# A change to a kernel

A Trainium2 kernel in Tile. Each change is traced through the code before it is run; then its result is given, and at the end why.

## The inputs

From the reference program:

~~~python
D_MODEL = 1024
BATCH = 1
SEQ = 1024
DEPTH = 1
SSM_GROUP = 16
SSM_GROUPS = D_MODEL // 32
SSM_WIDTH = SSM_GROUP * SSM_GROUPS
SSM_STATE = 64
DT_MIN = 1e-3
DT_MAX = 1e-1
FOX_HEAD_DIM = 64
FOX_HEADS = D_MODEL // 128
FOX_WIDTH = FOX_HEADS * FOX_HEAD_DIM
Q_BLOCK = 128
MEM_LEN = 256
MEM_HEADS = 4
MEM_HEAD_DIM = 128
MEM_WIDTH = MEM_HEADS * MEM_HEAD_DIM
FFN_HIDDEN = -(-8 * D_MODEL // (3 * 256)) * 256
N_BRANCHES = 2
RMS_EPS = 1e-6
SPLIT_Q = SSM_WIDTH
SPLIT_K = SPLIT_Q + FOX_WIDTH
SPLIT_V = SPLIT_K + FOX_WIDTH
SPLIT_F = SPLIT_V + FOX_WIDTH
SPLIT_G = SPLIT_F + FOX_HEADS
IN_WIDTH = SPLIT_G + N_BRANCHES * D_MODEL
kernel_name = "hybrid_s5_fox_gated_block"
~~~

The reference program's inputs, by name, type and shape:

~~~text
x: float32 [1, 1024, 1024]
mem: float32 [1, 256, 1024]
norm_mix: float32 [1, 1024]
w_in: float32 [1, 1024, 4104]
b_forget: float32 [1, 8]
lam_re: float32 [1, 32, 64]
lam_im: float32 [1, 32, 64]
log_dt: float32 [1, 32]
b_re: float32 [1, 32, 64, 16]
b_im: float32 [1, 32, 64, 16]
c_re: float32 [1, 32, 16, 64]
c_im: float32 [1, 32, 16, 64]
d_skip: float32 [1, 512]
w_glu: float32 [1, 512, 2048]
w_fox_o: float32 [1, 512, 1024]
w_mix_out: float32 [1, 1024, 1024]
norm_mem_q: float32 [1, 1024]
norm_mem_kv: float32 [1, 1024]
w_mem_q: float32 [1, 1024, 512]
w_mem_kv: float32 [1, 1024, 1024]
w_mem_o: float32 [1, 512, 1024]
norm_ffn: float32 [1, 1024]
w_ffn_in: float32 [1, 1024, 5632]
w_ffn_out: float32 [1, 2816, 1024]
norm_final: float32 [1024]
~~~

## The kernel

This version passes the check below. Parts that the changes do not touch are left out, as marked.

~~~python
from collections import namedtuple
from contextlib import ExitStack
import concourse.bass as bass
import concourse.tile as tile
from concourse import mybir
from concourse.masks import make_identity
from concourse._compat import with_exitstack
F32 = mybir.dt.float32
F32R = mybir.dt.float32r
I32 = mybir.dt.int32
BF16 = mybir.dt.bfloat16
AF = mybir.ActivationFunctionType
# ... lines 13 to 16 left out
P = 128
D = 1024
L = 1024
NT = 8
GRP = 32
NH = 8
DH = 64
# ... lines 24 to 27 left out
SLOT = 1040
WSLOT = 1088
NEG = -1.0e30
PSLOT = (0, 0, 1, 2, 3, 3, 4, 5, 5, 6, 7, 8, 9, 10, 10, 11)
# ... lines 32 to 47 stand in the diff
LN2_HI = 0.693359375
LN2_LO = -2.12194440e-4
INV_2PI = 0.15915494309189535
TWO_PI_1 = 6.28125
TWO_PI_2 = 1.934051513671875e-3
TWO_PI_3 = 6.283185307179586 - TWO_PI_1 - TWO_PI_2
MULT = [*range(1, 9), *range(0, 128, 8), *range(0, 1024, 128)]
# ... lines 55 to 57 left out
def f32(ap):
    return ap.bitcast(F32)
# ... lines 60 to 63 left out
class Act:
    def __init__(self, pool, tag, bufs, nk, n, kg=2, name="a", lazy=False):
        self.kg, self.width = kg, D // kg
        def mk(s, k, h):
            return pool.tile([P, D], F32R, tag=tag, bufs=bufs, name=f"{name}{s}{k}_{h}") \
                .rearrange("p (k c) -> p k c", k=kg)
        def half(h):
            for k in range(nk // kg):
                for s, t in (("h", self.hi), ("l", self.lo)):
                    t[k][h] = mk(s, k, h)
        n_h = n // self.width
        self.hi, self.lo = [[[None] * n_h for _ in range(nk // kg)] for _ in range(2)]
        self.half = half
# ... lines 77 to 88 left out
def weave(main, side, lead=0):
# ... lines 90 to 96 left out
class Shared:
    def __init__(self, pool):
        self.pool = pool
    def tmp(self, name, dt=F32):
        return self.pool.tile([P, D], dt, tag="tmp", bufs=6, name=name)
    def half(self, name, dt=F32):
        return self.pool.tile([P, 512], dt, tag="half", bufs=8, name=name)
class Block:
    BANKS = {"mm": 3, "sc": 2, "pv": 2, "misc": 1}
    def __init__(self, ctx, tc):
        self.tc, self.nc = tc, tc.nc
        nc = self.nc
        self.V, self.A, self.G, self.T, self.S = nc.vector, nc.scalar, nc.gpsimd, nc.tensor, nc.sync
        self.const = ctx.enter_context(tc.tile_pool(name="const", bufs=1))
        self.small = ctx.enter_context(tc.tile_pool(name="small", bufs=3))
        self.wpool = ctx.enter_context(tc.tile_pool(name="wpool", bufs=4))
        self.dram = ctx.enter_context(tc.tile_pool(name="dram", bufs=1, space=DRAM))
# ... lines 114 to 120 left out
    def bank(self, tag=None):
        if tag is None:
            self.nbank = (self.nbank + 1) % 5
            tag = ("mm", "sc", "mm", "sc", "mm")[self.nbank]
        return self.psum.tile([P, 512], F32, tag=tag, bufs=self.BANKS[tag], name=tag)
    def wload(self, src, pool_lo=False):
        cols = src.shape[-1]
        raw = self.wpool.tile([P, SLOT], F32, tag="raw", bufs=2, name="raw")
        self.S.dma_start(raw[:, :cols], src)
        hi = self.wpool.tile([P, WSLOT], F32R, tag="whi", name="whi")
        lo = self.wpool.tile([P, WSLOT], F32R, tag="wlo", name="wlo")
        self.split(hi[:, :cols], lo[:, :cols], raw[:, :cols], pool_lo)
        return hi, lo
    def wblock(self, src, nk, pool_lo=False):
# ... lines 135 to 145 left out
    def split(self, hi, lo, src, pool_lo=False):
        self.A.copy(hi, src)
        (self.G if pool_lo else self.V).tensor_sub(lo, src, f32(hi))
# ... lines 149 to 152 left out
        return self.rsqrt(ss, parts=2)
    def rsqrt(self, ms, parts=1):
# ... lines 155 to 167 left out
        V = self.V
        v, m, ri = [self.small.tile([P, 1], dt, name=s) for s, dt in (("fv", F32), ("fm", F32), ("fr", I32))]
        r = f32(ri)
        V.tensor_scalar(out=v, in0=a, scalar1=b, scalar2=None, op0=ALU.add)
        V.tensor_scalar(out=ri, in0=v.bitcast(I32), scalar1=-0.5, scalar2=RSQRT_BITS, op0=ALU.mult, op1=ALU.add)
        V.tensor_scalar(out=m, in0=v, scalar1=-0.5, scalar2=None, op0=ALU.mult)
# ... lines 174 to 181 left out
    def norm_scale(self, xs, src, r, gb, pool=False):
# ... lines 183 to 205 left out
        V = self.V
        xc, k, r, p = [tile_(s) for s in ("xc", "k", "r", "p")]
        V.tensor_scalar(out=xc, in0=X, scalar1=-87.0, scalar2=88.0, op0=ALU.max, op1=ALU.min)
        V.tensor_scalar(out=k, in0=xc, scalar1=INV_LN2, scalar2=MAGIC, op0=ALU.mult, op1=ALU.add)
        V.tensor_scalar(out=k, in0=k, scalar1=-MAGIC, scalar2=None, op0=ALU.add)
        V.scalar_tensor_tensor(out=r, in0=k, scalar=-LN2_HI, in1=xc, op0=ALU.mult, op1=ALU.add)
        V.scalar_tensor_tensor(out=r, in0=k, scalar=-LN2_LO, in1=r, op0=ALU.mult, op1=ALU.add)
        V.tensor_scalar(out=p, in0=r, scalar1=EXP_C[0], scalar2=None, op0=ALU.mult)
# ... lines 214 to 216 left out
        V.tensor_scalar(out=ib, in0=k, scalar1=127.0, scalar2=8388608.0, op0=ALU.add, op1=ALU.mult)
        return p, f32(ib)
    def sincos(self, pool, tmp_pool, X, n, tag):
        V = self.V
# ... lines 221 to 223 left out
        V.tensor_scalar(out=k, in0=X, scalar1=INV_2PI, scalar2=MAGIC, op0=ALU.mult, op1=ALU.add)
        V.tensor_scalar(out=k, in0=k, scalar1=-MAGIC, scalar2=None, op0=ALU.add)
        V.scalar_tensor_tensor(out=h, in0=k, scalar=-TWO_PI_1, in1=X, op0=ALU.mult, op1=ALU.add)
        V.scalar_tensor_tensor(out=h, in0=k, scalar=-TWO_PI_2, in1=h, op0=ALU.mult, op1=ALU.add)
        V.scalar_tensor_tensor(out=h, in0=k, scalar=-TWO_PI_3, in1=h, op0=ALU.mult, op1=ALU.add)
        V.tensor_scalar(out=h, in0=h, scalar1=0.5, scalar2=None, op0=ALU.mult)
        V.tensor_mul(h2, h, h)
        V.tensor_scalar(out=s, in0=h2, scalar1=SIN_C[0], scalar2=None, op0=ALU.mult)
        for a in SIN_C[1:]:
            V.scalar_tensor_tensor(out=s, in0=s, scalar=a, in1=h2, op0=ALU.add, op1=ALU.mult)
        V.scalar_tensor_tensor(out=s, in0=s, scalar=1.0, in1=h, op0=ALU.add, op1=ALU.mult)
        V.tensor_scalar(out=c, in0=h2, scalar1=COS_C[0], scalar2=None, op0=ALU.mult)
# ... lines 236 to 238 left out
        V.scalar_tensor_tensor(out=sn, in0=c, scalar=1.0, in1=s, op0=ALU.add, op1=ALU.mult)
        V.tensor_scalar(out=sn, in0=sn, scalar1=2.0, scalar2=None, op0=ALU.mult)
        V.tensor_mul(cs, s, s)
        V.tensor_scalar(out=cs, in0=cs, scalar1=-2.0, scalar2=1.0, op0=ALU.mult, op1=ALU.add)
        return sn, cs, s
@with_exitstack
def hybrid_block_kernel(ctx: ExitStack, tc: tile.TileContext, x, mem, norm_in, w_u, w_qk, w_v, w_gate, b_forget,
                        ssm_par, w_glu, w_fox_o, w_mix_out, norm_mem_q, w_mem_q, w_mem_kv, w_mem_o,
                        norm_ffn, w_ffn_in, w_ffn_out, norm_final, out):
    B = Block(ctx, tc)
    nc, V, A, G, T, S = B.nc, B.V, B.A, B.G, B.T, B.S
# ... lines 250 to 254 left out
    y_d = B.dram.tile([4, 8, 16, 8, P], F32, name="y_d")
    yo_d = B.dram.tile([2, 8, P, D], F32, name="yo_d")
    gate_d = B.dram.tile([2 * D, L], F32, name="gate_d")
    att_d = B.dram.tile([2, NH * DH, L], F32, name="att_d")
    cum_d = B.dram.tile([NH, 2, L], F32, name="cum_d")
    rd_d = B.dram.tile([NH, L], F32, name="rd_d")
    kv_d = B.dram.tile([4, P, D], F32, name="kv_d")
    ms_d = B.dram.tile([8, 2, P, D], F32, name="ms_d")
    f_d = B.dram.tile([2, 8, P, D], F32, name="f_d")
    big = ctx.enter_context(tc.tile_pool(name="big", bufs=16))
    uT = Act(big, "big", 16, 8, L, name="u")
    with tc.tile_pool(name="ssm", bufs=1) as sp:
        s5 = S5(B, sp, ssm_par)
        with tc.tile_pool(name="xin", bufs=1) as xp:
            stage_in(B, xp, s5, x, mem, norm_in, w_u, w_mem_kv, uT, u_d, kv_d)
        with tc.tile_pool(name="qp", bufs=1, reuse_waits="tile") as qp:
            stage_ssm(B, s5, qp, uT, w_gate, gate_d, u_d, y_d, yo_d, w_ffn_in, f_d)
    sh = Shared(ctx.enter_context(tc.tile_pool(name="sh", bufs=1, reuse_waits="tile")))
# ... lines 273 to 279 stand in the diff
def stage_in(B, xp, s5, x, mem, norm_in, w_u, w_mem_kv, uT, u_d, kv_d):
    V, A, T, S, small = B.V, B.A, B.T, B.S, B.small
    junk = xp.tile([P, D], BF16, name="junk")
    mT = Act(xp, "mT", 4, 8, ML, kg=4, name="m")
    tiles, ss, rs, raw, w, ps, us, kv = {}, {}, {}, {}, {}, {}, [], []
    names = {"m": -2, "n": -1, **{str(t): t for t in range(NT)}}
    gain = xp.tile([P, 16], F32, name="gain")
    def fetch(t):
        tiles[t] = xp.tile([P, D], F32, tag="xt", bufs=8, name="xt")
        S.dma_start(tiles[t], mem[(t + 2) * P:(t + 3) * P, :] if t < 0 else x[t * P:(t + 1) * P, :])
# ... lines 290 to 311 left out
    def evac(h, k):
        b, low = ps.pop(("t", h, k)), []
        for i in range(1 if h >= 0 else 2):
            kk, n, g0 = (k, 512, 8) if h >= 0 else (2 * k + i, ML, 0)
            hi, lo = uT.rhs(kk, h) if h >= 0 else mT.rhs(kk, 0)
            src, g = b[:, i * n:(i + 1) * n], gain[:, g0 + kk:g0 + kk + 1]
            A.activation(hi, src, AF.Copy, scale=g)
            low.append((lo, src, g, hi))
        for lo, src, g, hi in low:
            V.scalar_tensor_tensor(out=lo, in0=src, scalar=g, in1=f32(hi), op0=ALU.mult, op1=ALU.subtract)
    def spread():
        b = B.bank("misc")
        for t in range(2):
            row = xp.tile([P, P], F32, tag="rr", bufs=2, name="rr")
            V.tensor_scalar(out=row, in0=B.ident, scalar1=0.0, scalar2=rs[-1][:, t:t + 1], op0=ALU.mult, op1=ALU.add)
            T.transpose(b[:, t * P:(t + 1) * P], row, B.ident)
        rs["m"] = xp.tile([P, ML], F32, name="rm")
        A.copy(rs["m"], b[:, :ML])
    def wget(i):
        raw[i] = xp.tile([P, D], F32, tag="raw", bufs=2, name="rawx") if i % 4 > 1 else \
            B.wpool.tile([P, SLOT], F32, tag="raw", bufs=2, name="raw")[:, :D]
# ... lines 333 to 376 left out
    def ssm_out(q, h):
        if h == 0:
            us.append(xp.tile([P, D], F32, tag="kv", bufs=4, name="us"))
# ... lines 380 to 384 left out
    half = lambda a: (-1 if a[0] == "m" else int(a[0]), int(a[1]))
# ... lines 386 to 394 left out
        for step in steps.split():
            acts[step[0]](step[1:])
    first, rest = ORDER_IN.split("|")
# ... lines 398 to 400 left out
    B.tc.no_sync_barrier()
    take(rest)
def ffn_operands(B, pool, w_ffn_in, f_d, j):
    V, S = B.V, B.S
    r = {}
    def fetch():
        for i in range(2):
            r[i] = pool.tile([P, D], F32, name=f"fr{i}")
            S.dma_start(r[i], w_ffn_in[j, i])
    def put(n, src):
        st = pool.tile([P, D], F32R, tag="fst", bufs=2, name="fst")
        B.split(st[:, :512], st[:, 512:], src)
        S.dma_start(f_d[j, n], f32(st))
    def step(n):
        b11, b21, b12, b22 = [r[i][:, o:o + 512] for i in range(2) for o in (0, 512)]
        for d, a in {5: ((b11, b12),), 6: ((b11, b22),), 4: ((b21, b11),), 7: ((b12, b22),)}.get(n, ()):
# ... lines 417 to 439 stand in the diff
        elif n == 6:
# ... lines 441 to 448 stand in the diff
    w, gs = {}, {}
    def gate(j, h):
        if h == 0:
            w[j] = B.wblock(w_gate[j], 8)
        ps = B.bank()
        B.gemm_t(ps, *w[j], uT, h, 8)
        if h == 0:
            gs[j] = qp.tile([P, D], F32, tag="gs", bufs=2, name="gs")
        done = A.activation(by_step(gs[j], h), columns_of(ps), AF.Sigmoid).ins
        if h == 1:
            A.dma_start(gate_d[j * P:(j + 1) * P, :], gs.pop(j))
        return done
    gates = [lambda j=j, h=h: gate(j, h) for j in range(16) for h in range(2)]
    s5.weights(0)
    todo = {}
    for q in range(4):
        todo[4 + 7 * q] = [lambda q=q: s5.turn_weights(q)]
# ... lines 466 to 472 stand in the diff
            g()
        if i in EXTRA:
            with B.tc.issue_after(done):
# ... lines 476 to 483 stand in the diff
        w[p] = sh.tmp("wm1"), sh.tmp("wm2")
        for i in range(2):
            B.S.dma_start(w[p][i], w_mix_out[2 * p + i])
    def sums(p, part):
        w1, w2 = w[p]
        b11, b12, b21, b22 = w1[:, :512], w1[:, 512:], w2[:, :512], w2[:, 512:]
        for n, o, i in ((5, b11, b12), (7, b12, b22), (6, b22, b11), (4, b21, b22))[2 * part:2 * part + 2]:
            B.V.tensor_add(o, o, i)
            B.S.dma_start(ms_d[n, p // 2][:, 512 * (p % 2):512 * (p % 2) + 512], o)
    return [[lambda p=p: fetch(p) for p in range(4)], [lambda p=p, i=i: sums(p, i) for p in range(4) for i in range(2)]]
def stage_tail(B, big, s2, sh, x, glu, att_d, gate_d, kv_d, w_fox_o, w_mix_out, ms_d, f_d, g_cols, w_mem_q, w_mem_o, g_ffn,
               w_ffn_in, w_ffn_out, g_fin, out):
    nc, V, A, G, T, S, small, ident = B.nc, B.V, B.A, B.G, B.T, B.S, B.small, B.ident
    NS2 = 16
    def bslot(dt=F32, name="b"):
        return big.tile([P, D], dt, tag="big", name=name)
    def slot(dt=F32, name="t"):
        return s2.tile([P, D], dt, tag="t", bufs=NS2, name=name)
    tmp = sh.tmp
    def load(src, name):
        t_ = sh.half(name)
        S.dma_start(t_, src)
        return t_
    fox, sgs, ops, todo = {}, {}, {}, []
    aT = Act(s2, "t", NS2, 4, L, name="at")
    fraw, gbs = {}, {}
    def att_load(k):
        for h in range(2):
# ... lines 512 to 518 stand in the diff
            [B.wpool.tile([P, WSLOT], F32R, tag=tag, name=tag)[:, :D] for tag in ("whi", "wlo")]
        B.split(*pair, fraw.pop(p))
        fox[p] = [t_.rearrange("p (k c) -> p k c", k=4) for t_ in pair]
    def fox_gates(j):
        gbs[j] = [load(gate_d[D + j * P:D + (j + 1) * P, 512 * h:512 * h + 512], "gb") for h in range(2)]
    def fox_half(j, h):
        fh, fl = fox[j // 2]
        o = (j % 2) * P
        if h == 0:
            sgs[j] = glu.out.pop(j)
        po = B.bank(("misc", "sc")[h])
        B.gemm_t(po, fh[:, :, o:o + P], fl[:, :, o:o + P], aT, h, 4)
        gb = gbs[j][h]
        V.tensor_mul(gb, gb, po)
        V.tensor_add(sgs[j][:, 512 * h:512 * h + 512], sgs[j][:, 512 * h:512 * h + 512], gb)
# ... lines 534 to 642 stand in the diff
            if n > 3:
                S.dma_start(raw, ms_d[n, q])
            else:
                for i in range(2):
                    S.dma_start(raw[:, 512 * i:512 * i + 512],
                                w_mix_out[2 * (2 * q + i) + (n > 1)][:, 512 * (n > 2):512 * (n > 2) + 512])
            hl = [B.wpool.tile([P, WSLOT], F32R, tag=t_, name=t_)[:, :D] for t_ in ("whi", "wlo")]
# ... lines 650 to 655 stand in the diff
        ps = msets[n in (2, 7, 4)][i]
        gi = slice(i * P, (i + 1) * P)
        for k, (l_, r_) in enumerate(((hi, wh), (hi, wl), (lo, wh))):
            T.matmul(ps, l_[:, gi], r_, start=(n < 3 or n == 7) and p == 0 and k == 0, stop=p == 3 and k == 2,
                     skip_group_check=True)
    def mix_add(n, i):
        t, c, op = {1: (4, 0, ALU.add), 2: (4, 0, ALU.add), 6: (0, 0, ALU.add), 7: (0, 1, ALU.subtract),
                    5: (0, 1, ALU.subtract), 4: (0, 0, ALU.add), 3: (4, 1, ALU.subtract)}[n]
        h = H[t + i][:, 512 * c:512 * c + 512]
        V.tensor_tensor(out=h, in0=h, in1=msets[n in (2, 7, 4)][i], op=op)
    xss = {}
    gcol = s2.tile([P, 8], F32, name="gcol")
    S.dma_start(gcol, g_cols)
    def norm_rows(t):
        xs = xss[t] = bslot(name="xs")
        V.tensor_scalar(out=xs, in0=H[t], scalar1=B.rstd(H[t]), scalar2=None, op0=ALU.mult)
    def norm_cols(half, k):
        ps = B.bank(("misc", "pv", "pv")[k % 3])
        for i in range(4):
            T.transpose(ps[:, i * P:(i + 1) * P], xss[4 * half + i][:, k * P:(k + 1) * P], ident)
        g = gcol[:, k:k + 1]
# ... lines 677 to 683 stand in the diff
        residual(4 + i)
    for m, n in enumerate(MORDER[:5]):
        for p in range(4):
            for i in range(4):
                mix(n, p, i)
            drain(3)
        for i in range(4):
            if n == 2:
                residual(i)
            mix_add(n, i)
        mix_weights(MORDER[m + 2])
    wq = []
    u2.half(0)
    steps = [(n, i) for n in (4, 3) for i in range(4)]
    for m, (n, i) in enumerate(steps):
# ... lines 699 to 724 left out
    sc = float(DH * 2) ** -0.5
# ... lines 726 to 737 left out
        V.tensor_reduce(out=mx, in_=ps.rearrange("p (h k) -> p h k", h=2), axis=AX.X, op=ALU.max)
        V.tensor_scalar(out=mx, in0=mx, scalar1=-sc, scalar2=None, op0=ALU.mult)
# ... lines 740 to 777 left out
    steps = [(hf, b, tt) for hf in range(2) for b in range(2) for tt in range(4)]
# ... lines 779 to 799 left out
    def put(name, mk, i, src, neg=False):
        hi_, lo_ = blocks(name, mk)
        for kk in range(2):
            sv = src[:, kk * 256:(kk + 1) * 256].rearrange("p (k c) -> p k c", k=2)
            hi, lo = [a[kk][:, :, i * P:(i + 1) * P] for a in (hi_, lo_)]
            if neg:
                A.activation(hi, sv, AF.Copy, scale=-1.0)
                V.scalar_tensor_tensor(out=lo, in0=sv, scalar=-1.0, in1=f32(hi), op0=ALU.mult, op1=ALU.subtract)
            else:
                B.split(hi, lo, sv)
# ... lines 810 to 824 left out
        a11, a12, s1n, a22 = xa[:, :512], xa[:, 512:], sx[:, :512], sx[:, 512:]
# ... lines 826 to 829 left out
        V.scalar_tensor_tensor(out=a12, in0=a11, scalar=-1.0, in1=a12, op0=ALU.mult, op1=ALU.subtract)
# ... lines 831 to 842 left out
        raws[j] = B.wpool.tile([P, SLOT], F32, tag="raw", bufs=2, name="raw")[:, :D], tmp("rawb")
# ... lines 844 to 847 left out
        t_ = mk(F32R, f"wr{n}")
# ... lines 849 to 855 left out
        ra, rb = raws[j]
# ... lines 857 to 860 left out
        ra, rb = raws[j]
# ... lines 862 to 874 left out
        ra, rb = raws.pop(j)
# ... lines 876 to 881 left out
        hi, lo = comb[(None, "A11", "A12", "S4", "A22", "S1", "S2", "S3")[n]]
# ... lines 883 to 905 left out
        V.scalar_tensor_tensor(out=c1, in0=c1, scalar=-1.0, in1=b3, op0=ALU.mult, op1=ALU.subtract)
# ... lines 907 to 910 left out
        V.scalar_tensor_tensor(out=g[:, :512], in0=b1, scalar=-1.0, in1=a0, op0=ALU.mult, op1=ALU.mult)
        prod(j, 4, b3, False)
        add = V.tensor_add(a1, a1, b3)
# ... lines 914 to 922 left out
    def gated(p):
        ge, go = gs.pop(2 * p), gs.pop(2 * p + 1)
        a11, a21, a12, a22 = ge[:, :512], ge[:, 512:], go[:, :512], go[:, 512:]
        s24, s3 = slot(name="s24"), sh.half("s3")
        for n, a_ in ((1, a11), (2, a12), (4, a22)):
            S.dma_start(c_d[n, p], a_)
        V.tensor_sub(s3, a11, a21)
        V.tensor_sub(a21, a22, a21)
        V.scalar_tensor_tensor(out=s24[:, :512], in0=a21, scalar=-1.0, in1=a11, op0=ALU.mult, op1=ALU.subtract)
        V.scalar_tensor_tensor(out=s24[:, 512:], in0=s24[:, :512], scalar=-1.0, in1=a12, op0=ALU.mult,
                               op1=ALU.subtract)
        for n, a_ in ((7, s3), (5, a21), (6, s24[:, :512]), (3, s24[:, 512:])):
            S.dma_start(c_d[n, p], a_)
# ... lines 936 to 960 left out
    for n, mk in ((6, ring("whi")), (7, slot), (5, ring("wlo"))):
# ... lines 962 to 965 left out
    for n, mk in ((6, ring("whi")), (7, slot), (5, ring("wlo"))):
# ... lines 967 to 1012 left out
        hi, lo = ops[m]
# ... lines 1014 to 1022 left out
        V.tensor_tensor(out=h, in0=h, in1=sets[n in (2, 7, 4)][i], op=op)
# ... lines 1024 to 1026 left out
    def finish(t):
        r = B.rsqrt(ssq[:, 2 * t:2 * t + 2], parts=2)
        for c in range(2):
            cs = slice(512 * c, 512 * c + 512)
            V.scalar_tensor_tensor(out=Hf[t][:, cs], in0=Hf[t][:, cs], scalar=r, in1=gfin[:, cs], op0=ALU.mult,
                                   op1=ALU.mult)
            S.dma_start(out[t][:, cs], Hf[t][:, cs])
# ... lines 1034 to 1044 left out
    sets.append([B.bank(t_) for t_ in ("mm", "mm", "pv", "pv")])
# ... lines 1046 to 1067 left out
        raw = B.wpool.tile([P, SLOT], F32, tag="raw", bufs=2, name="hg")
# ... lines 1069 to 1072 left out
        src = Hf[t][:, cs] if cs is h0 else hg[t]
# ... lines 1074 to 1089 left out
    V.tensor_scalar(out=part, in0=ssq[:, 6:7], scalar1=EPS, scalar2=None, op0=ALU.add)
# ... lines 1091 to 1113 left out
class Glu:
    def __init__(self, B, sh, big, yo_d, w_glu, gate_d):
        self.B, self.sh, self.big, self.yo_d, self.w_glu, self.gate_d = B, sh, big, yo_d, w_glu, gate_d
# ... lines 1117 to 1122 left out
    def load(self, j):
        self.fetch(j)
        self.split(j, (1, 2, None, 3))
    def fetch(self, j):
        self.raw[j] = self.B.wpool.tile([P, SLOT], F32, tag="raw", bufs=2, name="raw")[:, :D]
        self.B.S.dma_start(self.raw[j], self.w_glu[j])
    def gates(self, j):
        self.ga[j] = [self.sh.half("ga") for _ in range(2)]
        for h, ga in enumerate(self.ga[j]):
            self.B.S.dma_start(ga, self.gate_d[j * P:(j + 1) * P, 512 * h:512 * h + 512])
    def split(self, j, names, pool_lo=False):
        pair = [self.B.wpool.tile([P, WSLOT], F32R, tag=t, name=t)[:, :D] for t in ("whi", "wlo")]
        self.B.split(*pair, self.raw[j], pool_lo)
        for i, n in enumerate(names):
            self.w[j, n] = [t[:, 256 * i:256 * i + 256].rearrange("p (k c) -> p k c", k=2) for t in pair]
    def sums(self, j):
        G = self.B.G
        b11, b21, b12, b22 = [self.raw[j][:, 256 * i:256 * i + 256] for i in range(4)]
        for d, a in ((b21, b22), (b11, b12), (b12, b22), (b21, b11), (b22, b11)):
            G.tensor_add(d, d, a)
    def rest(self, j):
        self.split(j, (5, 4, 7, 6), POOL_LO)
        del self.raw[j]
    def prod(self, j, n, ps, first):
        wh, wl = self.w.pop((j, n))
        for k in range(2):
            hi, lo = self.y[n, k]
# ... lines 1150 to 1152 left out
    def steps(self, j):
# ... lines 1154 to 1164 left out
        def p6():
            self.prod(j, 6, ev[j, 1], False)
            B.A.copy(self.out[j][:, 512:], ev[j, 1])
        def p7():
            ev[j, 3] = B.bank("mm" if early else "pv")
            self.prod(j, 7, ev[j, 3], True)
        def p5():
            if early:
                t = self.sh.tmp("gv")
                self.val[j] = t[:, :512], t[:, 512:]
            else:
                self.val[j] = [self.sh.half("gv") for _ in range(2)]
            v = self.val[j][1]
            self.prod(j, 5, ev[j, 1], False)
            B.A.copy(v, ev[j, 1])
            B.V.scalar_tensor_tensor(out=v, in0=v, scalar=-1.0, in1=ev[j, 3], op0=ALU.mult, op1=ALU.subtract)
        def p3():
            self.prod(j, 3, ev[j, 1], False)
            self.mark = B.A.activation(self.val[j][0], ev.pop((j, 1)), AF.Copy, scale=-1.0).ins
        def p4():
# ... lines 1185 to 1190 stand in the diff
    def gate(self, j):
        self.B.A.activation(self.out[j], self.out[j], AF.Sigmoid)
    def gated(self, j):
        for h, v in enumerate(self.val.pop(j)):
            cs = slice(512 * h, 512 * h + 512)
            self.B.V.tensor_mul(self.out[j][:, cs], self.out[j][:, cs], v)
class S5:
    def __init__(self, B, sp, par):
        self.B, self.sp, self.raw = B, sp, par
    def load(self):
        raw = self.sp.tile([P, 1584 + len(MULT)], F32, name="par")
        self.B.S.dma_start(raw, self.raw)
        v3 = lambda o: raw[:, o:o + 256].rearrange("p (j n) -> p j n", j=16)
        self.par = raw[:, 0:48]
        self.cT, self.braw = [v3(48), v3(304)], [v3(560), v3(816)]
        self.dm = raw[:, 1072:1584].rearrange("p (g m) -> p g m", g=GRP)
        self.mult = raw[:, 1584:]
    def prepare(self, xp):
        B, sp, cT, bb, par = self.B, self.sp, self.cT, self.braw, self.par
        V, A, G = B.V, B.A, B.G
# ... lines 1211 to 1234 left out
        sn, cs, sh = [t_.rearrange("p (j k) -> p j k", j=16)
# ... lines 1236 to 1283 left out
    def slot(self, name, bufs=1):
        return self.qp.tile([P, D], F32, tag=name, bufs=bufs, name=name)
    def weights(self, q):
        B, t2 = self.B, self.t2
        V, A, G = B.V, B.A, B.G
# ... lines 1289 to 1331 left out
    def turn_weights(self, q):
        B = self.B
        V, A, G, T, S = B.V, B.A, B.G, B.T, B.S
# ... lines 1335 to 1354 left out
    def states(self, q, u_d):
        B, t2 = self.B, self.t2
        V, A, G, T, S = B.V, B.A, B.G, B.T, B.S
# ... lines 1358 to 1394 left out
    def out(self, q):
        B = self.B
        Tt, xg, Gm, St = self.use
        self.yf = self.qp.tile([P, D], F32, name="yf")
        for b in range(2):
            ps = B.bank("pv")
# ... lines 1401 to 1406 left out
    def store(self, q, y_d):
        self.B.S.dma_start(y_d[q].rearrange("t m g c -> (t m) (g c)"), self.yf)
Projection = namedtuple("Projection", "load parts evac")
class Fox:
# ... lines 1411 to 1417 stand in the diff
                   for _ in range(4)]
        self.vl = [fp.tile([P, D], F32R, tag="vlo", bufs=4, name="vlo").rearrange("p (k c) -> p k c", k=2)
                   for _ in range(4)]
        for v_ in self.vh:
            G.memset(f32(v_[:, :, :, 64:65]), 1.0)
        self.fl = self.sh.half("fl")[:, :NT * NH].rearrange("p (t h) -> p t h", t=NT)
        self.bfb = fp.tile([P, NH], F32, name="bfb")
        B.S.dma_start(self.bfb, self.b_forget.partition_broadcast(P))
        wv = [B.wblock(self.w_v[kk], 2) for kk in range(4)]
        for f in fetches[:2]:
            f()
        for b, (c0, n) in ((1, (256, 264)), (0, (0, 256))):
            for t in range(NT):
                ps = B.bank()
# ... lines 1432 to 1435 left out
                src = ps[:, :256].rearrange("p (h d) -> p h d", h=4)
                hi = self.vh[t // 2][:, t % 2, 4 * b:4 * b + 4, 0:64]
                A.copy(hi, src)
                V.tensor_sub(self.vl[t // 2][:, t % 2, c0:c0 + 256].rearrange("p (h d) -> p h d", h=4), src, f32(hi))
                if b == 1:
                    V.tensor_copy(self.fl[:, t, :], ps[:, 256:264])
                    if t == NT - 1:
                        self.log_forget()
                elif t == 3:
                    self.cumulate()
                i = 8 * (1 - b) + t
                if i in (1, 2, 3, 4, 10, 12, 13, 14):
                    if i < 8:
                        sums.pop(0)()
                    else:
                        with B.tc.issue_after(self.logged):
# ... lines 1452 to 1457 stand in the diff
        both = self.sh.half("logf"), self.sh.half("logf")
        tmp = [t_[:, 64 * i:64 * i + 64] for t_ in both for i in range(8)]
        xl, ax, ee, s_, s2 = tmp[:5]
        V.tensor_tensor(out=xl.rearrange("p (t h) -> p t h", t=NT), in0=self.fl,
                        in1=bfb.unsqueeze(1).to_broadcast([P, NT, NH]), op=ALU.add)
        V.tensor_scalar(out=ax, in0=xl, scalar1=-1.0, scalar2=None, op0=ALU.mult)
        V.tensor_tensor(out=ax, in0=ax, in1=xl, op=ALU.min)
        pp, sc = B.exp_parts(lambda s: tmp[5 + "xc k r p ib".split().index(s)], ax)
        V.scalar_tensor_tensor(out=ee, in0=pp, scalar=1.0, in1=sc, op0=ALU.add, op1=ALU.mult)
        V.tensor_scalar(out=s_, in0=ee, scalar1=2.0, scalar2=None, op0=ALU.add)
        V.reciprocal(s_, s_)
        V.tensor_mul(s_, s_, ee)
        V.tensor_mul(s2, s_, s_)
        V.tensor_scalar(out=ee, in0=s2, scalar1=1.0 / 17, scalar2=None, op0=ALU.mult)
        for d in (15, 13, 11, 9, 7, 5, 3):
            V.scalar_tensor_tensor(out=ee, in0=ee, scalar=1.0 / d, in1=s2, op0=ALU.add, op1=ALU.mult)
# ... lines 1474 to 1477 left out
    def cumulate(self):
        B, fp, xl = self.B, self.fp, self.logf
        V, A, G, T, S = B.V, B.A, B.G, B.T, B.S
# ... lines 1481 to 1497 left out
    def setup(self):
        fp, G = self.fp, self.B.G
# ... lines 1500 to 1518 left out
        def load():
            raw = B.wpool.tile([P, SLOT], F32, tag="raw", bufs=2, name="raw")[:, :D]
            S.dma_start(raw, self.w_qk[h])
            wh = B.wpool.tile([P, WSLOT], F32R, tag="whi", name="whi")[:, :D]
            wl = B.wpool.tile([P, WSLOT], F32R, tag="wlo", name="wlo")[:, :D]
            B.split(wh, wl, raw)
            self.pj[h] = [t.rearrange("p (k c) -> p k c", k=8) for t in (wh, wl)]
# ... lines 1526 to 1571 left out
    def scores(self, h, qc, kt):
        B, fp = self.B, self.fp
        V, A, G, T = B.V, B.A, B.G, B.T
# ... lines 1575 to 1594 left out
    def values_hi(self):
        u = h, qc, kt, off, ph, pl = self.hi_todo.pop(0)
        self.lo_todo.append(u)
        if kt == 0:
            if qc == 0:
                self.num[h] = self.fp.tile([65, L], F32, tag="num", name="num")
            self.pvs[h, qc] = self.B.bank("pv")
        ps = self.pvs[h, qc]
        va, vl = self.vh[kt // 2][:, kt % 2, h, :], self.vl[kt // 2][:, kt % 2, h * DH:(h + 1) * DH]
        self.B.T.matmul(ps[0:65, off:], va, ph[:, off:], start=kt == 0, stop=False)
        self.B.T.matmul(ps[0:64, off:], vl, ph[:, off:], start=False, stop=False)
    def values_lo(self):
        h, qc, kt, off, ph, pl = self.lo_todo.pop(0)
        ps = self.pvs[h, qc]
        last = kt == 4 * qc + 3
        self.B.T.matmul(ps[0:65, off:], self.vh[kt // 2][:, kt % 2, h, :], pl[:, off:], start=False, stop=last)
# ... lines 1611 to 1635 stand in the diff
                glu.load_y(n)
        g0, g1, g2 = [glu.steps(j) for j in range(3)]
        glu.tail = g2
        filler = g0[:5] + g1[:2] + g0[5:] + g1[2:5] + g2[:2] + g1[5:]
        pro = [self.project(h) for h in range(NH)]
        for h in range(3):
            pro[h].load()
        for f in pro[0].parts[:8] + pro[0].evac[:1] + pro[0].parts[8:] + pro[0].evac[1:]:
            f()
        for f in pro[1].parts[:8] + pro[1].evac[:1]:
            f()
        weave(pro[1].parts[8:], self.row_max(0))
# ... lines 1648 to 1650 left out
        for h in range(NH):
            side = {i: [] for i in range(12)}
# ... lines 1653 to 1657 left out
            if h + 1 < NH:
                for i, f in enumerate(self.row_max(h + 1)):
                    side[(RSLOT_LATE if late else RSLOT)[i]].append(f)
                side[9].append(lambda: self.max_row(h + 1))
            if h + 2 < NH:
                n = 8 if h + 3 == NH else 16
                for i, f in enumerate(pro[h + 2].parts[:n]):
                    side[i if n == 8 else PSLOT[i]].append(f)
                side[9].append(pro[h + 2].evac[0])
                if n == 16:
                    side[11].append(pro[h + 2].evac[1])
            if h + 3 < NH:
                side[5].append(pro[h + 3].load)
            if late:
                for i, n in YLATE:
                    side[i].append(lambda n=n: load_y(n))
                side[GSLOT[0]].append(lambda: glu.load(0))
            if h == NH - 1:
# ... lines 1676 to 1682 stand in the diff
            for i, u in enumerate(units):
                self.scores(h, *u)
                for f in side[i]:
                    f()
                if len(self.hi_todo) > 2:
                    self.values_hi()
                if len(self.lo_todo) > 1:
                    self.values_lo()
        while self.hi_todo:
# ... lines 1692 to 1697 stand in the diff
    w_in = f["w_in"][0]
    def rows(w, nk):
        k, c = w.shape
        return w.reshape(k // (nk * P), nk, P, c).transpose(0, 2, 1, 3).reshape(k // (nk * P), P, nk * c)
# ... lines 1702 to 1705 left out
    glu = f["w_glu"][0].reshape(4, 8, 16, 2 * D).transpose(0, 2, 1, 3)[[0, 2, 1, 3]].reshape(512, 2 * D)
# ... lines 1707 to 1715 left out
    side = lambda a, b, n: np.concatenate([columns(a, n).reshape(-1, P, a.shape[0] // P, n),
# ... lines 1717 to 1738 left out
def kernel(**inputs):
# ... lines 1740 to 1746 left out
    for name, a in _laid_out(inputs).items():
        arrays[f"in_{name}_dram"] = a
        args.append(nc.dram_tensor(f"in_{name}_dram", a.shape, _mybir.dt.from_np(a.dtype), kind="ExternalInput").ap())
    for i, (shape, dtype) in enumerate(_OUTS):
        dt = _mybir.dt.from_np(_np.dtype(dtype))
        args.append(nc.dram_tensor(f"out_{i}_dram", shape, dt, kind="ExternalOutput").ap())
# ... lines 1753 to 1757 left out
~~~

## The check

Each version is built for the chip and then run in the instruction-level simulator with its race detector on. The run must end, and the outputs must be finite and agree with the reference within bounds. A version can fail by a data race, a semaphore race, a deadlock, NaN or inf, wrong values, a read of memory that it has not written, or a refusal by the build. The simulator fills memory that was never written with NaN and refuses most reads of bytes that still belong to an earlier tile. Tile gives a tile its slot at its first write; tiles of one tag take their slots in the order in which the code first writes them, while other ready work may be reordered; a deadlock over slots is found when the kernel is built.

## Change 1, to the kernel above

~~~diff
--- before.py
+++ after.py
@@ -32,16 +32,17 @@
 RSLOT = (0, 1, 2, 3, 4, 4, 5, 5, 6, 6, 7, 7)
 YLATE = ((0, 1), (1, 2), (3, 6), (5, 7), (8, 5), (10, 3))
 YLAST = ((0, 4),)
-GSLOT = (6, 0, 1, 3, 4, 6, 7, 8)
+GSLOT = (6, 0, 1, 3, 4, 6, 7, 8, 8, 10)
 GATE_POOL = True
-POOL_LO = True
+POOL_LO = False
+Y_AT = (0, 4, 5, 6, 8, 9, 11, 15)
 RSLOT_LATE = (0, 1, 2, 3, 4, 4, 5, 5, 6, 6, 7, 7)
 ORDER_IN = """
 Fm Fn G D0 D1 D2 F0 F1 D3 F2 F3 X24 Qm Qn R-1 Tm0 Tm1 Tm2 Tm3 Em0 Em1 W0 Em2 Em3 X6 W1 K0 D4 W2 K1 Q0 M D5 W3 j0 Q1 R0 k0 F4 K2 Q2 j1 W4 k1 S0v K3 F5 Q3 R1 j2 S1v W5 k2 V0 D6 j3 S2v k3 V1 S3v F6 | F7 D7 L T00 E00 T01 E01 T02 E02 T03 E03 W6 Q4 Q5 R2
 T04 E04 T05 E05 V2 D8 T06 E06 T07 E07 W7 V3 S4v S5v W8 v D9 U00 Q6 Q7 R3 S6v S7v W9 Da u00
 T10 E10 T11 E11 U10 Wa T12 E12 T13 E13 Db u10 T14 E14 U20 Wb T15 E15 T16 E16 T17 E17 u20 U30 P0 u30 P1 U01 P2 u01 U11 u11 P3 U21 P4 u21 U31 P5 u31
 """
-EXTRA = (5, 8, 8, 10, 11, 11, 14, 15, 15, 17, 18, 18, 21, 22, 22, 24, 24, 25, 25, 28, 29, 29, 31)
+EXTRA = (5, 8, 8, 10, 11, 11, 14, 15, 15, 17, 18, 18, 21, 22, 22, 24, 24, 25, 26, 27, 28, 29, 30, 31)
 MAGIC = 12582912.0
 RSQRT_BITS = 1597463007.0
 INV_LN2 = 1.4426950408889634
@@ -273,7 +274,8 @@
     glu = Glu(B, sh, big, yo_d, w_glu, gate_d)
     with tc.tile_pool(name="fox", bufs=1, reuse_waits="tile") as fp:
         Fox(B, fp, sh, uT, w_qk, w_v, b_forget[0], cum_d, rd_d, att_d).run(
-            glu, mix_sums(B, sh, w_mix_out, ms_d))
+            glu, mix_sums(B, sh, w_mix_out, ms_d), y_operands(B, lambda h: sh.tmp("fr") if h is not None else (
+                sh.half("fh", F32R), sh.half("fl", F32R)), y_d, yo_d, 1))
     with tc.tile_pool(name="st2", bufs=1, reuse_waits="tile") as s2:
         stage_tail(B, big, s2, sh, xt, glu, att_d, gate_d, kv_d, w_fox_o, w_mix_out, ms_d, f_d, norm_mem_q, w_mem_q,
                    w_mem_o, norm_ffn[0], w_ffn_in, w_ffn_out, norm_final, out)
@@ -417,23 +419,26 @@
             V.tensor_add(d, d, a)
         put(n, {1: b11, 2: b21, 3: b22, 5: b11, 6: b11, 4: b21, 7: b12}[n])
     return [fetch] + [lambda n=n: step(n) for n in (1, 2, 3, 5, 6, 4, 7)]
-def y_operands(B, pool, y_d, yo_d, p):
+def y_operands(B, mk, y_d, yo_d, p):
     V, S = B.V, B.S
     r = {}
     def fetch():
         for h in range(2):
-            r[h] = pool.tile([P, D], F32, name=f"fr{h}")
+            r[h] = mk(h)
             for q in range(2):
                 S.dma_start(r[h][:, 512 * q:512 * q + 512].rearrange("p (t c) -> p t c", t=4),
                             y_d[2 * p + q, 4 * h:4 * h + 4].rearrange("t m g c -> (m g) t c"))
     def put(n, src):
-        st = pool.tile([P, D], F32R, tag="fst", bufs=2, name="fst")
-        B.split(st[:, :512], st[:, 512:], src)
-        S.dma_start(yo_d[p, n], f32(st))
+        st = mk(None)
+        B.split(st[0], st[1], src)
+        if len(st) == 3:
+            S.dma_start(yo_d[p, n], f32(st[2]))
+        else:
+            for i in range(2):
+                S.dma_start(yo_d[p, n][:, 512 * i:512 * i + 512], f32(st[i]))
     def step(n):
         a11, a12, a21, a22 = [r[h][:, o:o + 512] for h in range(2) for o in (0, 512)]
         if n == 5:
-            put(4, a22)
             V.tensor_sub(a22, a22, a21)
         elif n == 7:
             V.tensor_sub(a21, a11, a21)
@@ -441,8 +446,8 @@
             V.scalar_tensor_tensor(out=a11, in0=a22, scalar=-1.0, in1=a11, op0=ALU.mult, op1=ALU.subtract)
         elif n == 3:
             V.scalar_tensor_tensor(out=a12, in0=a11, scalar=-1.0, in1=a12, op0=ALU.mult, op1=ALU.subtract)
-        put(n, {1: a11, 2: a12, 5: a22, 7: a21, 6: a11, 3: a12}[n])
-    return [fetch] + [lambda n=n: step(n) for n in (1, 2, 5, 7, 6, 3)]
+        put(n, {1: a11, 2: a12, 4: a22, 5: a22, 7: a21, 6: a11, 3: a12}[n])
+    return [fetch] + [lambda n=n: step(n) for n in (1, 2, 4, 5, 7, 6, 3)]
 def stage_ssm(B, s5, qp, uT, w_gate, gate_d, u_d, y_d, yo_d, w_ffn_in, f_d):
     A, S = B.A, B.S
     s5.qp = qp
@@ -466,7 +471,12 @@
         todo[5 + 7 * q] = [lambda q=q: s5.states(q, u_d)] + ([lambda q=q: s5.weights(q + 1)] if q < 3 else [])
         todo[9 + 7 * q] = [lambda q=q: s5.out(q), lambda q=q: s5.store(q, y_d)]
     extra = ffn_operands(B, qp, w_ffn_in, f_d, 0) + ffn_operands(B, qp, w_ffn_in, f_d, 1)
-    extra += y_operands(B, qp, y_d, yo_d, 0) + y_operands(B, qp, y_d, yo_d, 1)
+    def mk(h):
+        if h is not None:
+            return qp.tile([P, D], F32, name=f"fr{h}")
+        t = qp.tile([P, D], F32R, tag="fst", bufs=2, name="fst")
+        return t[:, :512], t[:, 512:], t
+    extra += y_operands(B, mk, y_d, yo_d, 0)
     done = None
     for i, f in enumerate(gates):
         for g in todo.get(i, []):
@@ -476,8 +486,6 @@
                 for _ in range(EXTRA.count(i)):
                     extra.pop(0)()
         done = f()
-    for f in extra:
-        f()
 def mix_sums(B, sh, w_mix_out, ms_d):
     w = {}
     def fetch(p):
@@ -512,7 +520,7 @@
             for i, dst in enumerate(aT.rhs(k, h)):
                 S.dma_start(f32(dst), att_d[i, k * P:(k + 1) * P, 512 * h:512 * h + 512])
     def fox_fetch(p):
-        fraw[p] = B.wpool.tile([P, SLOT], F32, tag="raw", bufs=2, name="raw")[:, :D]
+        fraw[p] = slot(name="fr") if p < 2 else B.wpool.tile([P, SLOT], F32, tag="raw", bufs=2, name="raw")[:, :D]
         S.dma_start(fraw[p], w_fox_o[p])
     def fox_split(p):
         pair = [bslot(F32R, "wf") for _ in range(2)] if p < 3 else \
@@ -534,109 +542,35 @@
     def operands(p):
         e, o = sgs.pop(2 * p), sgs.pop(2 * p + 1)
         a11, a21, a12, a22 = e[:, 512:], e[:, :512], o[:, 512:], o[:, :512]
-        def op(n):
-            src = {1: a11, 2: a12, 5: a21, 6: a11, 3: a12, 4: a22}.get(n)
+        m7 = []
+        def add(n):
             if n == 7:
-                src = sh.half("m7")
-                V.tensor_sub(src, a11, a21)
+                m7.append(sh.half("m7"))
+                V.tensor_sub(m7[0], a11, a21)
             elif n == 5:
                 V.tensor_sub(a21, a22, a21)
             elif n == 6:
                 V.scalar_tensor_tensor(out=a11, in0=a21, scalar=-1.0, in1=a11, op0=ALU.mult, op1=ALU.subtract)
             elif n == 3:
                 V.scalar_tensor_tensor(out=a12, in0=a11, scalar=-1.0, in1=a12, op0=ALU.mult, op1=ALU.subtract)
+        def op(n, after):
+            if after:
+                add(after)
+            src = m7.pop() if n == 7 else {1: a11, 2: a12, 5: a21, 6: a11, 3: a12, 4: a22}[n]
             late = p == 1 or p == 2 and n not in (3, 4)
             t_ = (bslot if late else slot)(F32R, "mo")
             ops[n, p] = t_[:, :512], t_[:, 512:]
             B.split(*ops[n, p], src)
-        return [(i, p, lambda n=n: op(n)) for i, n in enumerate((1, 2, 7, 5, 6, 3, 4))]
+        chain = (1, 2, 7, 5, 6, 3, 4)
+        ahead = {1: 7, 2: 5, 5: 6, 6: 3}
+        return [(i, p, lambda n=n: op(n, ahead.get(n))) for i, n in enumerate(chain)]
     def drain(n):
         for f in todo[:n]:
             f[2]()
         del todo[:n]
-    steps = {j: glu.steps(j) for j in range(3, 8)}
-    steps[2] = glu.tail
-    def products():
-        glu.fetch(3)
-        for j in range(3):
-            glu.gates(j)
-        glu.rest(2)
-        for k in range(4):
-            att_load(k)
-        for j in range(2, 8):
-            p6, p7, p5, p3, p4 = steps[j][-5:]
-            if j < 7:
-                glu.split(j + 1, (1, 2, None, 3))
-            p6()
-            if j > 2:
-                glu.gated(j - 1)
-                glu.gates(j)
-            else:
-                fox_fetch(0)
-                fox_split(0)
-            p7()
-            p5()
-            if j == 2:
-                for i in range(2):
-                    glu.gate(i)
-                    for h in range(2):
-                        glu.gate_value(i, h)
-            glu.gate_value(j, 1)
-            if j < 7:
-                glu.sums(j + 1)
-                for f in steps[j + 1][:2]:
-                    f()
-            if j == 2:
-                for i in range(2):
-                    glu.gated(i)
-            drain(2)
-            if j > 2:
-                fox_gates(j - 3)
-            p3()
-            p4()
-            glu.gate_value(j, 0)
-            drain(2)
-            if j < 7:
-                glu.rest(j + 1)
-            if j < 6:
-                glu.fetch(j + 2)
-            if j > 2:
-                fox_half(j - 3, 0)
-                glu.gate(j)
-                drain(1)
-                fox_half(j - 3, 1)
-                if j % 2 == 0:
-                    if j == 4:
-                        todo.extend(operands(0))
-                    fox_fetch(j // 2 - 1)
-                    fox_split(j // 2 - 1)
-                drain(1)
-            else:
-                glu.gate(j)
-        glu.gated(7)
-        todo.extend(operands(1))
-        fox_fetch(3)
-        fox_split(3)
-        for j in range(5, 8):
-            fox_gates(j)
-            for h in range(2):
-                fox_half(j, h)
-                drain(1)
-            if j % 2:
-                todo.extend(operands(j // 2))
-                todo.sort(key=lambda f: f[:2])
-    glu.spare = lambda: slot(name="sg")
-    with B.tc.manual_schedule():
-        products()
-    B.tc.no_sync_barrier()
-    MORDER = (1, 2, 6, 7, 5, 4, 3)
-    H = {}
-    u2 = Act(s2, "t", NS2, 8, L, name="u2", lazy=True)
-    msets = [[B.bank(t_) for t_ in tags] for tags in (("mm", "mm", "mm", "sc"), ("misc", "pv", "pv", "sc"))]
+    steps = {j: glu.steps(j) for j in range(4, 8)}
+    steps[3] = glu.tail
     wm = {}
-    def residual(t):
-        H[t] = bslot(name=f"h{t}")
-        S.dma_start(H[t], x[t])
     def mix_weights(n):
         for q in range(2):
             raw = B.wpool.tile([P, SLOT], F32, tag="raw", bufs=2, name="raw")[:, :D]
@@ -650,6 +584,89 @@
             B.split(*hl, raw)
             for i in range(2):
                 wm[n, 2 * q + i] = [t_[:, 512 * i:512 * i + 512] for t_ in hl]
+    def fox_whole(j, n):
+        for h in range(2):
+            fox_half(j, h)
+            drain(n)
+    def products():
+        fox_fetch(0)
+        for k in range(4):
+            att_load(k)
+        for j in range(3, 8):
+            p6, p7, p5, p3, p4 = steps[j][-5:]
+            p6()
+            if j < 7:
+                glu.split(j + 1, (1, 2, None, 3))
+            p7()
+            p5()
+            if j == 3:
+                glu.gated(0)
+            if j < 7:
+                glu.sums(j + 1)
+                for f in steps[j + 1][:2]:
+                    f()
+            glu.gated(j - 1)
+            if j == 3:
+                glu.gates(1)
+            drain(2)
+            if j > 3:
+                fox_gates(max(0, j - 3) if j > 4 else 0)
+            p3()
+            if j < 7:
+                glu.rest(j + 1)
+            if j < 5:
+                glu.fetch(j + 3)
+            p4()
+            glu.gate_value(j, 1)
+            glu.gate_value(j, 0)
+            if j < 7:
+                glu.gates(j + 1)
+            drain(2)
+            if j == 3:
+                fox_split(0)
+            glu.gate(j)
+            if j == 3:
+                for h in range(2):
+                    glu.gate_value(1, h)
+                glu.gate(1)
+                glu.gated(1)
+            if j == 4:
+                fox_whole(0, 0)
+                fox_gates(1)
+                fox_whole(1, 0)
+                todo.extend(operands(0))
+                fox_fetch(1)
+                fox_split(1)
+            elif j > 4:
+                fox_whole(j - 3, 1)
+                if j == 6:
+                    fox_fetch(2)
+                    fox_split(2)
+        glu.gated(7)
+        todo.extend(operands(1))
+        fox_fetch(3)
+        fox_split(3)
+        fox_gates(5)
+        for j in range(5, 8):
+            fox_whole(j, 1)
+            if j < 7:
+                fox_gates(j + 1)
+            if j == 5:
+                mix_weights(1)
+            if j % 2:
+                todo.extend(operands(j // 2))
+                todo.sort(key=lambda f: f[:2])
+    glu.spare = lambda: slot(name="sg")
+    with B.tc.manual_schedule():
+        products()
+    B.tc.no_sync_barrier()
+    MORDER = (1, 2, 6, 7, 5, 4, 3)
+    H = {}
+    u2 = Act(s2, "t", NS2, 8, L, name="u2", lazy=True)
+    msets = [[B.bank(t_) for t_ in tags] for tags in (("mm", "mm", "mm", "sc"), ("misc", "pv", "pv", "sc"))]
+    def residual(t):
+        H[t] = bslot(name=f"h{t}")
+        S.dma_start(H[t], x[t])
     def mix(n, p, i):
         hi, lo = ops[n, p]
         wh, wl = wm[n, p]
@@ -677,7 +694,6 @@
         hi, lo = u2.rhs(k, half)
         A.activation(hi, ps, AF.Copy, scale=g)
         V.scalar_tensor_tensor(out=lo, in0=ps, scalar=g, in1=f32(hi), op0=ALU.mult, op1=ALU.subtract)
-    mix_weights(1)
     drain(2)
     mix_weights(2)
     for i in range(4):
@@ -1185,6 +1201,33 @@
             self.prod(j, 4, ev[j, 3], False)
             B.V.tensor_add(self.out[j][:, 512:], self.out[j][:, 512:], ev.pop((j, 3)))
         return [p1, p2, p6, p7, p5, p3, p4]
+    def block(self, j, side):
+        p6, p7, p5, p3, p4 = self.tail[-5:]
+        self.tail = self.steps(j + 1)
+        p6()
+        side[0]()
+        self.split(j + 1, (1, 2, None, 3))
+        p7()
+        self.fetch(j + 2)
+        p5()
+        self.gates(0)
+        self.sums(j + 1)
+        for f in self.tail[:2]:
+            f()
+        self.rest(j + 1)
+        self.fetch(j + 3)
+        p3()
+        for h in range(2):
+            self.gate_value(0, h)
+        self.gates(j)
+        p4()
+        side[1]()
+        self.gate(0)
+        self.gate_value(j, 1)
+        self.gate_value(j, 0)
+        self.gates(j + 1)
+        self.gate(j)
+        side[2]()
     def gate_value(self, j, h):
         v = self.val[j][h]
         self.B.G.tensor_mul(v, v, self.ga[j][h])
@@ -1411,7 +1454,7 @@
     def __init__(self, B, fp, sh, uT, w_qk, w_v, b_forget, cum_d, rd_d, att_d):
         self.B, self.fp, self.sh, self.uT, self.w_qk, self.w_v, self.b_forget = B, fp, sh, uT, w_qk, w_v, b_forget
         self.cum_d, self.rd_d, self.att_d = cum_d, rd_d, att_d
-    def values_of_v(self, fetches, sums):
+    def values_of_v(self, fetches, sums, y_ops):
         B, fp, uT = self.B, self.fp, self.uT
         V, A, G = B.V, B.A, B.G
         self.vh = [fp.tile([P, SLOT], F32R, tag="vhi", bufs=4, name="vhi").rearrange("p (k h d) -> p k h d", k=2, h=NH)
@@ -1452,6 +1495,8 @@
                             sums.pop(0)()
                 if i in (3, 5):
                     fetches[2 + i // 5]()
+                if i in Y_AT:
+                    y_ops.pop(0)()
     def log_forget(self):
         B, fp, V, S = self.B, self.fp, self.B.V, self.B.S
         bfb = self.bfb
@@ -1611,25 +1656,34 @@
         if last:
             self.B.A.copy(by_step(self.num[h], qc), columns_of(ps[0:65, :]))
             if qc == 1:
-                self.finish(h)
+                self.final = self.finish(h)
     def finish(self, h):
         B, S = self.B, self.B.S
         num = self.num.pop(h)
         rc = B.small.tile([P, NT], F32, name="rc")
         S.dma_start(rc, num[64:65, :].rearrange("o (p c) -> o p c", c=NT))
-        B.V.reciprocal(rc, rc)
-        S.dma_start(self.rd_d[h].rearrange("(p c) -> p c", c=NT), rc)
-        rb = self.fp.tile([64, L], F32, tag="rb", bufs=2, name="rb")
-        self.spread[h] = S.dma_start(rb, self.rd_d[h].partition_broadcast(64)).ins
-        B.V.tensor_mul(num[0:64, :], num[0:64, :], rb)
-        hi = self.fp.tile([64, L], F32R, tag="rb", bufs=2, name="ahi")
-        lo = self.fp.tile([64, L], F32R, tag="rb", bufs=2, name="alo")
-        B.split(hi, lo, num[0:64, :])
-        for i, a in enumerate((hi, lo)):
-            S.dma_start(self.att_d[i, h * DH:(h + 1) * DH, :], f32(a))
-    def run(self, glu, extra):
+        rb = []
+        def spread():
+            B.V.reciprocal(rc, rc)
+            S.dma_start(self.rd_d[h].rearrange("(p c) -> p c", c=NT), rc)
+            rb.append(self.fp.tile([64, L], F32, tag="rb", bufs=2, name="rb"))
+            self.spread[h] = S.dma_start(rb[0], self.rd_d[h].partition_broadcast(64)).ins
+        def quotient():
+            B.V.tensor_mul(num[0:64, :], num[0:64, :], rb[0])
+        def parts():
+            hi = self.fp.tile([64, L], F32R, tag="rb", bufs=2, name="ahi")
+            lo = self.fp.tile([64, L], F32R, tag="rb", bufs=2, name="alo")
+            B.split(hi, lo, num[0:64, :], h == NH - 1)
+            for i, a in enumerate((hi, lo)):
+                S.dma_start(self.att_d[i, h * DH:(h + 1) * DH, :], f32(a))
+        if h == NH - 1:
+            return spread, quotient, parts
+        spread()
+        quotient()
+        parts()
+    def run(self, glu, extra, y_ops):
         B, fp, S = self.B, self.fp, self.B.S
-        self.values_of_v(*extra)
+        self.values_of_v(*extra, y_ops)
         self.setup()
         def load_y(n):
             with B.tc.issue_after(self.spread[NH - 4]):
@@ -1676,7 +1730,7 @@
                 for i, n in YLAST:
                     side[i].append(lambda n=n: load_y(n))
                 for i, f in zip(GSLOT[1:], (lambda: glu.sums(0), lambda: glu.rest(0), lambda: glu.load(1), lambda: glu.sums(1),
-                                            lambda: glu.rest(1), lambda: glu.load(2), lambda: glu.sums(2))):
+                                            lambda: glu.rest(1), lambda: glu.load(2), lambda: glu.sums(2), lambda: glu.fetch(3), lambda: glu.rest(2))):
                     side[i].append(f)
                 for i, f in enumerate(filler):
                     side[i * 12 // len(filler)].append(f)
@@ -1692,6 +1746,9 @@
             self.values_hi()
         while self.lo_todo:
             self.values_lo()
+        with B.tc.manual_schedule():
+            glu.block(2, self.final)
+        B.tc.no_sync_barrier()
 def _laid_out(inputs):
     import numpy as np
     f = {k: np.ascontiguousarray(v) for k, v in inputs.items()}
~~~

### Trace

1. The hunks in order.
- Constants: `GSLOT` grows to ten entries, `POOL_LO` turns False, `Y_AT` is new, `EXTRA` has new indices.
- Kernel body: `Fox.run` gets `y_operands(..., 1)`, built on tags "tmp" and "half" of pool `sh`.
- `y_operands`: takes `mk`; n=4 becomes its own step; `put` takes two or three views.
- `stage_ssm`: only p=0 remains, and the closing `for f in extra` is gone.
- `fox_fetch`: p<2 uses tag "t".
- `operands`: sums run ahead of the splits.
- `products`: starts at j=3; `mix_weights(1)` moves inside.
- `Glu.block`: new, runs j=2 and starts j=3 inside Fox.
- `values_of_v`: pops `y_ops`.
- `finish`: head 7 returns three closures.
- Side list: gains `glu.fetch(3)` and `glu.rest(2)`.

2. Is any of `extra` lost now that the final loop is gone? Two `ffn_operands` lists give 8+8, and `y_operands` gives 1+7=8, so 24. The new `EXTRA` counts 24 entries, the last being 31, a gate index below 32. All are popped. The y fetch is item 16, at i=24. It reads `y_d[0]` and `y_d[1]`, stored at i=9 and i=16. Closed.

3. `Y_AT` has 8 entries within 0..15, and `i = 8 * (1 - b) + t` takes each value once, so all 8 `y_ops` run. They read `y_d[2]` and `y_d[3]`, the last stored at i=30 of `stage_ssm`. The steps run 1,2,4,5,7,6,3. Step 4 puts a22 before step 5 executes `V.tensor_sub(a22, a22, a21)`, so the order of values is the old one. With two views, `put` writes both 512-column halves of `yo_d[p, n]`, the same layout as `f32(st[2])`.

4. Can "tmp" (6 slots) deadlock in `values_of_v`? Two fetches take 4, and the y fetch at i=0 takes 2: full. At i=1 and i=2 the sums for p=0 finish. `fetches[2]` comes at i=3 and reuses those two. Sums for p=1 end at i=4, and `fetches[3]` comes at i=5. It fits. "half" (8 slots): `fl` holds 1, and puts at i=4,5,6 hold 6 until their DMAs end. `logf` then wants 2 at i=7, and one is free while the other comes from a finished put. Nothing in a put waits on `logf`, so no cycle forms.

5. `finish(7)`. `self.final` is set on each qc==1; heads 0..6 give None and head 7, last in the FIFO, gives the tuple. `num` is popped but kept by the closures. `side[0]` makes `rc` reciprocal, stores `rd_d` and loads `rb`; `side[1]` multiplies; `side[2]` splits and stores. Tag "rb" has two slots: rb, ahi, then alo in the slot of rb, whose last reader is `quotient`, already issued. The Pool subtraction touches only SBUF, so the PSUM ban on GpSimd in the Trainium skill's PSUM page is not met. `self.spread[NH - 4]` is written by head 4 immediately, so `load_y` still finds it.

6. Weights around `block(2)`. Pairs whi/wlo, 4 slots. `glu.rest(2)` sits in `side[10]`: live then are both pairs of j=1 and both of j=2, exactly 4. The filler has 21 items; the last two, `g1[5:]`, fall at 10 and 11 and free j=1. In the block `split(3)` makes 3, and `rest(3)` makes 4, before p3(2) and p4(2) free two. Raw (2 slots): `fetch(3)` sits beside raw 2; `rest(2)` frees raw 2; `fetch(4)` takes it; `rest(3)` frees raw 3; `fetch(5)` takes it. Later `fetch(j + 3)` gives 6 at j=3 after `rest(4)`, and 7 at j=4 after `rest(5)`. Every j from 3 to 7 is fetched once.

7. "half" in the block, assuming j=2 uses half-sized values: v[1], two for ga 0, v[0], two for ga 2, two for ga 3 make 8 even if nothing were freed, and both `gate_value(0, h)` precede `gates(j)`. In the tail at j=3, val 2 is freed by `gated(2)`, then `gates(1)` takes 2; the peak is 6. At j=5: v[1], ga 5 (2), m7, gb (2), v[0] make 7; ga 5 is freed before `gates(6)`, so 7 again. It fits.

8. "tmp" for the outputs. Does `self.tail[:2]` for j=3 need `glu.spare`, which is set only in `stage_tail`? The lines that allocate `out[j]` are left out. What is printed fits tmp for out 3: val 0, val 1 and out 0..3 are six, and the old order began j=3 with the same set live. The old code at j=5 needed out 6 while out 0..5 were live, which points to the spare being for j=6. This remains an inference.

9. With that reading, out 4 is first written at j=3 after `glu.gated(0)` frees val 0. Out 5 comes at j=4, after `glu.gated(1)`. Out 7 comes at j=6 before that trip's drain. `operands(0)` has had 2+2+2=6 drains at j=5, so only n=4 is left. That reads a22 of `o`, while out 0 was last read by step 6, so its slot is free. Fits.

10. Every gate step: `gates` runs for 0,2,3 in the block, 1 at j=3, and j+1 after. `gate_value` and `gate` cover 0 and 2 in the block, 1 and 3 at j=3. `gated` covers 0, 2, 1 at j=3, then j-1, then 7. `fox_whole(0)` and `(1)` at j=4 follow `gated(0)` and `gated(1)`. `fox_gates` gives 0,1 at j=4, then 2,3,4, then 5,6,7, each before its `fox_whole`. `fox_whole(4)` at j=7 follows `gated(4)` at j=5.

11. Tag "big": apparently 14 tiles of y (7 n, two k) plus 2 for fox 0 is 16. `fox_split(1)` follows `fox_whole(1, 0)`; `fox_split(2)` follows `fox_whole(3, 1)`. Each finds the previous pair released. Tag "t" (16): fr0 plus 8 of `aT` is 9, freed at `fox_split(0)`; then 8 of `aT`, 7 of `operands(0)` and one spare make 16.

12. `operands`: op(1) first computes m7 = a11-a21 and splits the untouched a11. op(2) turns a21 into a22-a21 after m7 has read it. op(5) rewrites a11 after n=1 was split. op(6) rewrites a12 after n=2. Sorting on (i, p) keeps the chain of each p in order, so no source is overwritten early. After `products` 15 items remain, the first (0,3) and (1,3). `drain(2)` therefore makes ops[1,3] and ops[2,3] before `mix(1, 3, i)`.

13. `mix_weights(1)` in `products` uses the raw slots after `fox_split(3)`, and 2 pairs plus the pair of fox 3 is 3 of 4. It reads `w_mix_out` only. `wm` is defined above it. `mix_weights(2)` comes after all readers of fox 3.

14. PSUM: for j=2, p7 in the block takes "pv" unless it is early. The last attention readers of "pv" were issued before, and Tile orders the reuse by tile. `att_d` for head 7 is stored in `side[2]`, before `att_load` in program order, and is a tracked DRAM tile.

15. Weighing: no count closes wrongly, and several fit exactly (24 extras, 4 pairs, 6 tmp), as a passing version would. The riskiest new access is the start of j=3 inside Fox, where out 3 is allocated by lines that are left out. The printed slot counts favour tmp, and the placement of `glu.gated(0)` before the next first write agrees. A failure there would be a refused build or a slot deadlock. The forecast is that the version passes.

Verdict before the run: it passes the check (chance of passing: 80 in 100).

### Result

The version passed the check.

## Why change 1 passed

A near version deadlocked:

~~~text
DeadlockException: Deadlock detected!
Tile sg_5953 (needed by I-5960, InstTensorCopy from kernel.py::1176) is waiting for a slot of tag 'tmp' of pool 'sh' (bufs=6); all of that tag's slots are held by gv_5547, gv_5686, sg_5452, sg_5557, sg_5709, sg_5828.
Tile raw_5988 (needed by I-5989, InstDMACopy from kernel.py::1144) is waiting for a slot of tag 'raw' (without tag= or offset=, a tile's tag is its name) of pool 'wpool' (bufs=2); all of that tag's slots are held by raw_5806, raw_5848.
If the tiles on a line above must be live at the same time, raise bufs= for their tag or give some of them another tag.
  line 1810, in kernel: with _tile.TileContext(nc) as tc:
~~~

From that version to this one:

~~~diff
--- before.py
+++ after.py
@@ -600,10 +600,10 @@
             p7()
             p5()
+            if j == 3:
+                glu.gated(0)
             if j < 7:
                 glu.sums(j + 1)
                 for f in steps[j + 1][:2]:
                     f()
-            if j == 3:
-                glu.gated(0)
             glu.gated(j - 1)
             if j == 3:
~~~

The tightest place is tag "tmp" of pool `sh`, with `bufs=6`, when trip j=3 of `products` starts output 4. Live there are the gated values of j=0 and j=1 (`t = self.sh.tmp("gv")`) and outputs 0 to 3, which is six. The first steps of j=4 (`for f in steps[j + 1][:2]`) write output 4 and need a seventh slot. The moved `glu.gated(0)` is the last reader of value 0, since `self.val.pop(j)` is multiplied into output 0. Placed before that loop, it frees one slot.

The near version's message lists exactly this set: `gv_5547`, `gv_5686` and four `sg` tiles, with `sg_5953` waiting. There `glu.gated(0)` stood after the loop. `products()` runs under `manual_schedule()`, which keeps the written order on each engine, so on VectorE the release lay behind the `tensor_add` of `p2` into output 4, and that add waits for the copy that needed the slot.

The waiting `raw_5988` is likely `glu.fetch(6)`. It needs `glu.rest(4)`, which stands behind the stuck copy, and `raw_5806` and `raw_5848` are then likely the raws of j=4 and j=5. It is a consequence, not a second cause.

The rule comes from the check's text and the message: a slot is taken at the first write, and the build finds a cycle over slots.

On a chip. No chip run of this version is shown, and a pass in the simulator leaves that open.

The trace in hindsight. The forecast was right. Step 9, on the count of step 8, decided it: output 4 is first written "after `glu.gated(0)` frees val 0". The near version's message confirms the six live tiles.

One false number, in step 6: "The filler has 21 items". The slices hold 5+2+2+3+2+2 = 16; the last two still fall at 10 and 11, so the pair count stands.

Steps 7, 8, 9, 11 and 14 leaned on left-out lines: the size of value 2, where output tiles are allocated, which output uses `glu.spare`, the y tiles in "big", and `early`. The message settles that values 0 and 1 and four outputs are in "tmp"; the pass settles that the build finds no slot deadlock.

To carry over. When the steps of a software pipeline are reordered inside a manual schedule, list the live tiles of each full tag just before every first write, and check that the last reader of one of them is issued earlier.
